# A change to a kernel

A Trainium2 kernel in raw Bass for eight cores. Each change is traced through the code before it is run; then its result is given, and at the end why.

## The inputs

From the reference program:

~~~python
D_MODEL = 2048
BATCH = 8
SEQ = 2048
DEPTH = 1
N_META = 16
POOL_WIDTH = D_MODEL // 2
POOL_WINDOWS = (2, 4, 8, 16)
N_POOL_GROUPS = len(POOL_WINDOWS)
POOL_GROUP_DIM = POOL_WIDTH // N_POOL_GROUPS
CONV_WIDTH = D_MODEL // 2
CONV_KERNEL = 31
D_FF = 4 * D_MODEL
IN_COLS = POOL_WIDTH + 2 * CONV_WIDTH + 2 * D_MODEL
RMS_EPS = 1e-6
LN_EPS = 1e-5
def setup_inputs(seed: int = 0) -> dict:
    key = jax.random.key(seed)
    ks = jax.random.split(key, 24)
    f32 = jnp.float32
    n = lambda k, shape, s: jax.random.normal(k, shape, f32) * s
    gain = lambda k, shape: 1.0 + 0.05 * jax.random.normal(k, shape, f32)
    return {
        "x": jax.random.normal(ks[0], (BATCH, SEQ, D_MODEL), f32),
        "meta": n(ks[1], (N_META, D_MODEL), 1.0),
        "g_pre_mix": gain(ks[2], (DEPTH, D_MODEL)),
        "w_in": n(ks[3], (DEPTH, D_MODEL, IN_COLS), D_MODEL ** -0.5),
        "w_pool_grp": n(ks[4], (DEPTH, N_POOL_GROUPS, POOL_GROUP_DIM, POOL_GROUP_DIM), POOL_GROUP_DIM ** -0.5),
        "pool_scale": gain(ks[5], (DEPTH, POOL_WIDTH)),
        "w_pool_out": n(ks[6], (DEPTH, POOL_WIDTH, D_MODEL), POOL_WIDTH ** -0.5),
        "w_dw": n(ks[7], (DEPTH, CONV_KERNEL, CONV_WIDTH), CONV_KERNEL ** -0.5),
        "b_dw": n(ks[8], (DEPTH, CONV_WIDTH), 0.02),
        "conv_ln_g": gain(ks[9], (DEPTH, CONV_WIDTH)),
        "conv_ln_b": n(ks[10], (DEPTH, CONV_WIDTH), 0.02),
        "w_conv_out": n(ks[11], (DEPTH, CONV_WIDTH, D_MODEL), CONV_WIDTH ** -0.5),
        "w_o": n(ks[12], (DEPTH, D_MODEL, D_MODEL), D_MODEL ** -0.5),
        "g_post_mix": gain(ks[13], (DEPTH, D_MODEL)),
        "g_pre_mlp": gain(ks[14], (DEPTH, D_MODEL)),
        "w_up": n(ks[15], (DEPTH, D_MODEL, D_FF), D_MODEL ** -0.5),
        "w_down": n(ks[16], (DEPTH, D_FF, D_MODEL), D_FF ** -0.5),
        "g_post_mlp": gain(ks[17], (DEPTH, D_MODEL)),
    }
~~~

## The kernel

This version passes the check below. Parts that the changes do not touch are left out, as marked.

~~~python
import contextlib
import itertools
import numpy as np
import concourse.bass as bass
import concourse.mybir as mybir
# ... lines 6 to 11 stand in the diff
D = 2048
SEQ = 2048
NMETA = 16
CW = 1024
KCONV = 31
TP = 1024
NPASS = SEQ // TP
RMS_EPS = 1e-6
# ... lines 20 to 23 left out
class Counts:
    def __init__(self):
        self.now = {}
        self.value = {}
        self.strict = False
    def restart(self, strict):
        self.now = {}
        self.strict = strict
    def up(self, sem, *step):
        n = self.now.get(sem, 0) + 1
        self.now[sem] = n
        assert self.value.setdefault((sem,) + step, n) == n, (sem, step)
        return 1
    def at(self, sem, *step):
        if self.strict:
            return self.value[(sem,) + step]
        return self.value.get((sem,) + step, 1)
class Dry:
    def then_inc(self, sem, n):
        return self
    def wait_ge(self, sem, n):
        return self
    def step(self, *a, **k):
# ... lines 47 to 49 left out
def build_program():
    nc = bass.Bass("TRN2", target_bir_lowering=False, dynamic_dma_scratch_size=DMA_SCRATCH)
    def din(name, shape):
        return nc.dram_tensor(name, list(shape), F32, kind="ExternalInput").ap()
# ... lines 54 to 61 left out
    w_up_d = din("w_up", [32, 128, 4096])
    w_dn_d = din("w_dn", [32, 128, 4096])
    out_d = nc.dram_tensor("out", [16, 128, SEQ], F32, kind="ExternalOutput").ap()
    h_d = nc.dram_tensor("h_keep", [16, 128, SEQ], F32, kind="Internal").ap()
# ... lines 66 to 72 stand in the diff
    ptr = [SB_BASE]
    def room(nbytes):
        at = ptr[0]
        ptr[0] += (nbytes + 31) // 32 * 32
        return at
    cst = sb(room(344 * 4), [128, 344], F32, "cst")
    wdw = cst[:, 0:248]
    gpm, gpl, gqm, gql = (cst[:, 248 + 16 * i:264 + 16 * i] for i in range(4))
    psc, bdw, lng, lnb = (cst[:, 312 + 8 * i:320 + 8 * i] for i in range(4))
    ones_f = sb(room(512), [128, 128], F32, "ones")
    eps = sb(room(12), [128, 3], F32, "eps")
    halo_z = sb(room(480), [128, 8, 15], F32, "haloz")
    halo_a = sb(room(480), [128, 8, 30], BF16, "haloa")
    wgrp = sb(room(4096), [128, 4, 2, 256], BF16, "wgrp")
    R0 = room(4 * 8192)
    U0 = room(32768)
    F0 = room(65536)
    H0 = room(32768)
    A0 = room(8 * 1056 * 2)
    P0 = room(16384)
# ... lines 93 to 100 stand in the diff
    gsb = [sb(F0 + 32768 * h + 16384, [128, 16, 512], BF16, f"gsb{h}") for h in range(2)]
    hid = sb(H0, [128, 16, TP], BF16, "hid")
    cc = sb(H0, [128, 8, TP], F32, "cc")
    pB = [[sb(H0 + 4096 * j + 2048 * h, [128, 512], BF16, f"pB{j}_{h}") for j in range(8)] for h in range(2)]
    hsq = sb(H0, [128, 8, 512], F32, "hsq")
    vst = sb(H0 + 16384, [128, 2, TP], F32, "vst")
    sgst = sb(H0 + 24576, [128, 2, TP], F32, "sgst")
    aa = sb(A0, [128, 8, 1056], BF16, "aa")
    pA = sb(P0, [128, 8, TP], BF16, "pA")
    def piece(i, name):
        return sb(S0 + 2048 * i, [128, 512], F32, name)
    acs, acq = piece(0, "acs"), piece(1, "acq")
    csq = [piece(2 + i, f"csq{i}") for i in range(2)]
    sa = [[sb(U0 + 16384 * (1 - h) + 2048 * i, [128, 512], F32, f"sa{h}{i}") for i in range(8)] for h in range(2)]
    idle = piece(4, "idle")
    tb = [piece(6 + i, f"tb{i}") for i in range(2)]
# ... lines 117 to 122 stand in the diff
    x_r = [accY, accH]
    n_r = [r_o, piece(9, "rn1")]
    i_r = [r_o, piece(7, "ri1")]
    xsq0 = [accY, accH]
    metaT = sb(S0 + 2048, [128, 16, 16], F32, "metaT")
    msq = sb(S0 + 3072, [128, 16, 16], F32, "msq")
    vm = sb(S0, [128, 8, 16], F32, "vm")
# ... lines 130 to 143 left out
    IN_AT = {"z": 0, "v": 4, "g": 8, "ga": 12, "gb": 20}
    RAW, NEXT = FRONT[:3], FRONT[3:6]
    SUMS_AT, ROOT_AT = (15, 2), (15, 3)
    SQUARES_AT = {(3, 3): (0, 1), (8, 3): (2, 3), (12, 0): (4, 5), (15, 0): (6, 7)}
# ... lines 148 to 162 stand in the diff
        for h in range(2):
            for og in range(4):
                ahead += [(("po", s, h, og), w_half_d[og]), (("co", s, h, og), w_half_d[4 + og])]
            if h == 0:
                ahead += [(("wo", s, 0, t), w_half_d[8 + t]) for t in range(8)]
# ... lines 168 to 179 stand in the diff
            after_pool[tile_no["wo", s, 1, t]] = s
    def cols(s, h):
        return slice(s * TP + h * 512, s * TP + h * 512 + 512)
    def groups(s):
        if s + 1 < NPASS:
            return [(0, 0, 512), (1, 0, 512)]
        return [(0, 0, 512), (1, 0, 256), (1, 256, 256)]
    LAST = NPASS - 1
    T = Counts()
    BK = {}
    with contextlib.ExitStack() as es:
        def semaphore(name):
            return es.enter_context(nc.semaphore("s_" + name))
        mm_done, act_done, dve_done = semaphore("mm_done"), semaphore("act_done"), semaphore("dve_done")
        tile_in = [semaphore(f"tile{i}") for i in range(8)]
# ... lines 195 to 201 left out
        h_kept = [semaphore(f"h_kept{i}") for i in range(2)]
# ... lines 203 to 206 left out
        def bank_of(*step):
            return banks[BK.get(step, 0)]
# ... lines 209 to 212 left out
        def tensor(e):
# ... lines 214 to 222 left out
            def next_bank(step, by):
                i = ring[0] % 6
                ring[0] += 1
                return take(i, step, by)
            def arrive(name):
                i = tile_no[name]
                e.wait_ge(tile_in[slot_of[i]], 16 * slot_use[i])
                return slots[slot_of[i]]
            def leave(name):
                T.value[("mm", "tile", tile_no[name])] = T.now["mm"]
            def group(step, by, w, n, c0, nk, rhs, pace=None, cols_n=512):
                bk = next_bank(step, by)
                for k in range(nk):
                    if pace is not None:
                        pace(k)
                    inst = e.matmul(bk[:, 0:cols_n], lhsT=w[:, k * n + c0:k * n + c0 + 128], rhs=rhs(k), start=(k == 0),
                                    stop=(k == nk - 1))
                inst.then_inc(mm_done, T.up("mm", *step))
            def raw_tile(kind, h, w):
                steps = [(kind, 0, oc, h) for oc in range(2)]
                bks = [next_bank(step, "act" if h == 1 and kind != "z" else "dve") for step in steps]
                for k in range(16):
# ... lines 245 to 248 left out
                    for oc in range(2):
                        inst = e.matmul(bks[oc], lhsT=w[:, k * 256 + oc * 128:k * 256 + oc * 128 + 128], rhs=raw[:, k, :],
# ... lines 251 to 253 left out
            def meta_group(kind, j, w, c0, i):
                step = ("m" + kind, j)
                bk = take(6 + i, step, "act")
# ... lines 257 to 260 left out
            def ones_sum(step, acc, by, bk=6, n=512, c0=0):
                b = take(bk, step, by)
                e.matmul(b[:, c0:c0 + n], lhsT=ones_f, rhs=acc, start=True, stop=True).then_inc(
                    mm_done, T.up("mm", *step))
# ... lines 265 to 284 left out
            for s in range(NPASS):
# ... lines 286 to 313 left out
                def group_maps():
                    if s == 0:
                        e.wait_ge(wgrp_in, 16)
                    for g in range(4):
                        e.wait_ge(dve_done, T.at("dve", "dsb", s, 2 * g + 1))
                        for h in range(2):
                            for dj in range(2):
                                bk = next_bank(("grp", s, 2 * g + dj, h), "act")
                                for kc in range(2):
                                    inst = e.matmul(bk, lhsT=wgrp[:, g, kc, dj * 128:(dj + 1) * 128],
# ... lines 324 to 349 left out
                def convolved(h, pr):
                    w = arrive(("co", s, h, pr // 2))
                    for j in (2 * pr, 2 * pr + 1):
                        pace = None
                        if j == 0:
                            pace = lambda k: e.wait_ge(act_done, T.at("act", "pB", s, h, k))
# ... lines 356 to 358 left out
                def out_tile(h, t):
                    w = arrive(("wo", s, h, t))
                    for oc in range(2):
                        pace = None
                        if t == 0 and oc == 0:
                            pace = lambda k: e.wait_ge(dve_done, T.at("dve", "m", s, h, k))
# ... lines 365 to 383 left out
                def up_tile(q, t, halves):
                    w = arrive(("up", s, q, t))
                    for oc in range(2):
                        for h in halves:
                            pace = None
                            if q == 0 and t == 0 and oc == 0:
                                pace = lambda k: e.wait_ge(act_done, T.at("act", "u2", s, h, k))
                            group(("up", s, q, 2 * t + oc, h), "act", w, 256, oc * 128, 16, lambda k: U[:, h, k, :], pace)
                            if q == 0 and t == 0 and oc == 0 and h == 0:
                                e.wait_ge(dve_done, T.at("dve", "ay", s, 1, 15))
# ... lines 394 to 437 stand in the diff
                            e.wait_ge(dve_done, T.at("dve", "af", s, g - 1, 15))
                            ones_sum(("NF", s, g - 1), (accY, accH)[h0][:, d0:d0 + n0], "act", 6, n0)
            last = len(groups(LAST)) - 1
            h, c0, n = groups(LAST)[last]
            e.wait_ge(dve_done, T.at("dve", "af", LAST, last, 15))
            ones_sum(("NF", LAST, last), (accY, accH)[h][:, c0:c0 + n], "act", 6, n)
        def scalar(e):
            def root(step, dst, n=512, bias=eps[:, 0:1]):
                e.wait_ge(mm_done, T.at("mm", *step))
                e.activation(out=dst, in_=bank_of(*step)[:, 0:n], func=AF.Sqrt, scale=1.0 / D,
                             bias=bias).then_inc(act_done, T.up("act", *step))
            def x_square(h, k):
# ... lines 450 to 456 left out
                e.activation(out=dst, in_=F[:, h, k, :], func=AF.Square).then_inc(act_done, T.up("act", "q0", h, k))
            e.wait_ge(dve_done, T.at("dve", "consts"))
            e.wait_ge(cst_in, 16)
            def raw_u(k):
                e.activation(out=raw[:, k, :], in_=F[:, 0, k, :], func=AF.Copy, scale=gpm[:, k:k + 1]).then_inc(
# ... lines 462 to 471 left out
            e.activation(out=msq, in_=metaT, func=AF.Square).then_inc(act_done, T.up("act", "msq"))
            def in_evict(kind, s, j, h):
                e.wait_ge(mm_done, T.at("mm", kind, s, j, h))
                bk = bank_of(kind, s, j, h)
                half = slice(h * 512, (h + 1) * 512)
                if kind == "v":
                    if j >= 2:
                        e.wait_ge(dve_done, T.at("dve", "glu", s, j - 2))
                    e.activation(out=vst[:, j % 2, half], in_=bk, func=AF.Copy).then_inc(
# ... lines 481 to 505 left out
            def meta_evict(kind, j):
                e.wait_ge(mm_done, T.at("mm", "m" + kind, j))
                bk = bank_of("m" + kind, j)
# ... lines 509 to 531 left out
            def ln_silu(s, h, j):
                e.wait_ge(dve_done, T.at("dve", "lnscale", s, h, j))
                e.activation(out=pB[h][j], in_=cc[:, j, h * 512:(h + 1) * 512], func=AF.Silu, scale=lng[:, j:j + 1],
                             bias=lnb[:, j:j + 1]).then_inc(act_done, T.up("act", "pB", s, h, j))
            n_hq = 0
            for s in range(NPASS):
                def first_tap(j):
                    e.wait_ge(dve_done, T.at("dve", "ahalo", s, j if j < 4 else 7))
                    e.activation(out=cc[:, j, :], in_=aa[:, j, 0:TP], func=AF.Identity,
                                 scale=wdw[:, j * KCONV:j * KCONV + 1], bias=bdw[:, j:j + 1]).then_inc(
# ... lines 542 to 590 left out
                for kind, t in FRONT[6 if s == 0 else 0:]:
# ... lines 592 to 594 left out
                    for oc in range(2):
                        for h in range(2):
                            in_evict(kind, s, 2 * t + oc, h)
                            if gate:
                                at = (n_gate, 2 * oc + h)
                                for j in SQUARES_AT.get(at, ()):
                                    conv_square(s, 0, j)
                                if at == ROOT_AT:
                                    ln_root(s, 0)
                    if s == 0 and kind in ("v", "g", "z"):
# ... lines 605 to 611 stand in the diff
                    if (kind, t) == ("z", 3):
                        first_tap(2)
                        first_tap(3)
                    if gate and n_gate in (4, 6):
# ... lines 616 to 623 left out
                def y_evict(h, oc):
                    e.wait_ge(mm_done, T.at("mm", "y", s, h, oc))
                    if oc == 0:
                        e.wait_ge(dve_done, T.at("dve", "m", s, h, 15))
                    bk = bank_of("y", s, h, oc)
                    e.activation(out=F[:, h, oc, :], in_=bk, func=AF.Copy).then_inc(act_done, T.up("act", "yc", s, h, oc))
                    e.activation(out=bk, in_=bk, func=AF.Square).then_inc(act_done, T.up("act", "yq", s, h, oc))
                def mlp_in(h, k):
# ... lines 632 to 634 left out
                    e.activation(out=U[:, h, k, :], in_=F[:, h, k, :], func=AF.Copy, scale=gpl[:, k:k + 1]).then_inc(
                        act_done, T.up("act", "u2", s, h, k))
                def h_square(h, k, n):
                    if k == 0:
                        if h == 0:
                            e.wait_ge(mm_done, T.at("mm", "NO", s, 1))
                    elif n >= 3:
                        e.wait_ge(dve_done, T.at("dve", "hqn", s, n - 3))
                    e.activation(out=(accY, accH)[h] if k == 0 else hqs[n % 3], in_=F[:, h, k, :],
                                 func=AF.Square).then_inc(act_done, T.up("act", "hq", s, h, k))
                def relu(q, jj, h, n):
                    e.wait_ge(mm_done, T.at("mm", "up", s, q, jj, h))
                    if n >= NRS:
                        e.wait_ge(dve_done, T.at("dve", "rs", s, n - NRS))
                    e.activation(out=rs[n % NRS], in_=bank_of("up", s, q, jj, h), func=AF.Relu).then_inc(
                        act_done, T.up("act", "up", s, q, jj, h))
# ... lines 651 to 681 left out
                for i in range(16):
                    relu(0, i, 1, n)
                    n += 1
                    for c in range(2):
                        h_square(i // 8, 2 * (i % 8) + c, nq)
# ... lines 687 to 710 stand in the diff
                        for i in range(32):
                            h, k = i // 16, i % 16
                            r = rowX_no(s + 1, h, k)
                            e.wait_ge(rowX_in[r % 3], 16 * (r // 3 + 1))
                            if i > 0:
                                e.wait_ge(dve_done, T.at("dve", "a1", s + 1, (i - 1) // 16, (i - 1) % 16))
                            e.activation(out=banks[7], in_=rowX[r % 3], func=AF.Square).then_inc(
                                act_done, T.up("act", "q1", s + 1, h, k))
                for g, (h, c0, w) in enumerate(groups(s)):
                    for oc in range(16):
                        part = F[:, h, oc, c0:c0 + w]
                        e.wait_ge(dve_done, T.at("dve", "dn3", s, g, oc, "sum"))
                        e.activation(out=bank_of("dn3", s, g, oc)[:, 0:w], in_=part, func=AF.Square).then_inc(
                            act_done, T.up("act", "fq", s, g, oc))
                        if s == LAST:
                            e.activation(out=part, in_=part, func=AF.Copy, scale=gql[:, oc:oc + 1]).then_inc(
# ... lines 727 to 736 stand in the diff
            def inverse(r, *step):
                e.wait_ge(act_done, T.at("act", *step))
                e.reciprocal(out=r, in_=r).then_inc(dve_done, T.up("dve", "inv", *step))
                e.wait_ge(dve_done, T.at("dve", "inv", *step))
            e.memset(ones_f, 1.0)
            e.memset(eps[:, 0:1], RMS_EPS)
            e.memset(eps[:, 1:2], LN_EPS)
            e.memset(eps[:, 2:3], 4.0 * RMS_EPS ** 1.5)
            e.memset(halo_a, 0.0).then_inc(dve_done, T.up("dve", "consts"))
            def raw_u(k):
                e.wait_ge(x1_in[k // 4], 16)
                if k == 0:
                    e.wait_ge(mm_done, T.at("mm", "v", 0, 1, 0))
                e.tensor_scalar(out=raw[:, k, :], in0=F[:, 1, k, :], scalar1=gpm[:, k:k + 1], scalar2=None,
                                op0=ALU.mult).then_inc(dve_done, T.up("dve", "ux", 1, k))
            def x_sum(h, k):
                acc = xsq0[h]
# ... lines 754 to 757 left out
            def scaled(h, k):
                e.scalar_tensor_tensor(out=U[:, h, k, :], in0=F[:, h, k, :], scalar=gpm[:, k:k + 1], in1=i_r[h],
                                       op0=ALU.mult, op1=ALU.mult).then_inc(dve_done, T.up("dve", "u", 0, h, k))
            def raw_evict(kind, h):
                half = slice(h * 512, (h + 1) * 512)
                for j in range(2):
                    e.wait_ge(mm_done, T.at("mm", kind, 0, j, h))
# ... lines 765 to 769 left out
                    e.tensor_tensor(out=out, in0=bank_of(kind, 0, j, h), in1=i_r[h], op=ALU.mult).then_inc(
                        dve_done, T.up("dve", kind, 0, j, h))
            def raw_scaled(kind):
                held = vst if kind == "v" else sgst
                for j in range(2):
                    e.wait_ge(act_done, T.at("act", kind, 0, j, 1))
                    e.tensor_tensor(out=held[:, j, 512:1024], in0=held[:, j, 512:1024], in1=i_r[1], op=ALU.mult).then_inc(
# ... lines 777 to 827 left out
            for s in range(NPASS):
# ... lines 829 to 879 left out
                        e.wait_ge(mm_done, T.at("mm", "tile", tile_no["gb", 0, 2]))
# ... lines 881 to 972 left out
                def square_hid(q, jj, h, n):
                    e.wait_ge(act_done, T.at("act", "up", s, q, jj, h))
                    e.tensor_tensor(out=hid[:, jj, h * 512:(h + 1) * 512], in0=rs[n % NRS], in1=rs[n % NRS],
                                    op=ALU.mult).then_inc(dve_done, T.up("dve", "hid", s, q, jj, h))
                    T.value[("dve", "rs", s, n)] = T.now.get("dve", 1)
# ... lines 978 to 1009 left out
                ahead = 12
# ... lines 1011 to 1071 left out
                for i in range(16):
                    square_hid(0, i, 1, n)
                    n += 1
                    for c in range(2):
                        h, k = i // 8, 2 * (i % 8) + c
# ... lines 1077 to 1096 stand in the diff
                                    acc = x_r[hh]
                                    e.wait_ge(act_done, T.at("act", "q1", s + 1, hh, k))
                                    if k == 0:
                                        e.tensor_copy(out=acc, in_=banks[7]).then_inc(
                                            dve_done, T.up("dve", "a1", s + 1, hh, 0))
                                    else:
                                        add(acc, banks[7], acc, "a1", s + 1, hh, k)
                def f_sum(g, oc):
                    h, c0, w = groups(s)[g]
                    acc = (accY, accH)[h][:, c0:c0 + w]
# ... lines 1107 to 1113 stand in the diff
                    r = rowV_no("U", s + 1, h, k)
                    e.wait_ge(rowV_in[r % 6], 16 * (r // 6 + 1))
                    e.scalar_tensor_tensor(out=U[:, h, k, :], in0=rowV[r % 6], scalar=gpm[:, k:k + 1],
                                           in1=n_r[h], op0=ALU.mult, op1=ALU.mult).then_inc(
                        dve_done, T.up("dve", "u", s + 1, h, k))
                for g, (h, c0, w) in enumerate(groups(s)):
                    for oc in range(17):
                        if oc < 16:
                            part = F[:, h, oc, c0:c0 + w]
                            e.wait_ge(mm_done, T.at("mm", "dn3", s, g, oc))
# ... lines 1124 to 1129 left out
                        if g > 0 and oc == 2:
                            h0, d0, w0 = groups(s)[g - 1]
# ... lines 1132 to 1139 left out
            last = len(groups(LAST)) - 1
            h, c0, w = groups(LAST)[last]
# ... lines 1142 to 1144 left out
        def gpsimd(e):
            for i, src in enumerate(tiles):
# ... lines 1147 to 1150 left out
                if i == tile_no["po", 0, 0, 0]:
                    e.wait_ge(halved, 16 * len(HALVED))
                if slot_before[i] is not None:
                    e.wait_ge(mm_done, T.at("mm", "tile", slot_before[i]))
                if i in after_conv:
                    for j in (4, 5, 6, 7):
# ... lines 1157 to 1163 stand in the diff
            e.dma_start(out=cst, in_=cst_d).then_inc(cst_in, 16)
            for g in range(8):
                e.dma_start(out=F[:, 0, 2 * g:2 * g + 2, :],
                            in_=x_d[2 * g:2 * g + 2].rearrange("k p t -> p k t")[:, :, cols(0, 0)]).then_inc(x0_in[g], 16)
            e.dma_start(out=metaT.rearrange("p k t -> p (k t)"), in_=meta_d).then_inc(meta_in, 16)
            e.wait_ge(tile_in[6], 16)
# ... lines 1170 to 1172 left out
            def keep_out(s, h, g):
                e.wait_ge(dve_done, T.at("dve", "fin", s, h, 4 * g + 3))
                e.dma_start(out=out_d[4 * g:4 * g + 4].rearrange("k p t -> p k t")[:, :, cols(s, h)],
                            in_=F[:, h, 4 * g:4 * g + 4, :]).then_inc(out_kept[h], 16)
# ... lines 1177 to 1181 left out
            def row_v(kind, s, h, k):
# ... lines 1183 to 1189 left out
                src = x_d if kind == "U" else h_d
                e.dma_start(out=rowV[n % 6], in_=src[k][:, cols(s, h)]).then_inc(rowV_in[n % 6], 16)
            for s in range(NPASS):
                e.wait_ge(mm_done, T.at("mm", "yb", s, 0, 15))
# ... lines 1194 to 1197 left out
                e.wait_ge(mm_done, T.at("mm", "yb", s, 1, 15))
# ... lines 1199 to 1204 left out
                e.dma_start(out=h_d.rearrange("k p t -> p k t")[:, :, cols(s, 0)], in_=F[:, 0, :, :]).then_inc(
                    h_kept[0], 16)
                e.wait_ge(dve_done, T.at("dve", "h", s, 1, 15))
# ... lines 1208 to 1218 stand in the diff
                    for h in range(2):
                        for k in range(16):
                            row_v("H", s, h, k)
# ... lines 1222 to 1228 stand in the diff
                    rowU_in[i], 16)
            for i in range(4):
                last_rows(0, i)
            for g, (h, c0, w) in enumerate(groups(LAST)):
                for i in range(4):
                    e.wait_ge(dve_done, T.at("dve", "fin", LAST, g, i))
                    at = LAST * TP + h * 512 + c0
                    e.dma_start(out=out_d[4 * i:4 * i + 4].rearrange("k p t -> p k t")[:, :, at:at + w],
                                in_=F[:, h, 4 * i:4 * i + 4, c0:c0 + w]).then_inc(out_kept[h], 16)
                    if h == 0:
                        last_rows(1, i)
            e.wait_ge(out_kept[0], 64 * NPASS)
            e.wait_ge(out_kept[1], 64 * NPASS + 64)
# ... lines 1242 to 1259 left out
        return np.asarray(v, dtype=np.float32).reshape(n, 128).T
# ... lines 1261 to 1265 left out
        np.asarray(w_dw, dtype=np.float32)[0].T.reshape(8, 128, KCONV).transpose(1, 0, 2).reshape(128, 8 * KCONV),
        chan(np.asarray(g_pre_mix)[0], 16), chan(np.asarray(g_pre_mlp)[0], 16), chan(np.asarray(g_post_mix)[0], 16),
        chan(np.asarray(g_post_mlp)[0], 16), chan(np.asarray(pool_scale)[0], 8), chan(np.asarray(b_dw)[0], 8),
        chan(np.asarray(conv_ln_g)[0], 8), chan(np.asarray(conv_ln_b)[0], 8)], axis=1)
# ... lines 1270 to 1290 left out
~~~

## The check

Each version is built for the chip and then run in the instruction-level simulator with its race detector on. The run must end, and the outputs must be finite and agree with the reference within bounds. A version can fail by a data race, a semaphore race, a deadlock, NaN or inf, wrong values, a read of memory that it has not written, or a refusal by the build. The simulator fills memory that was never written with NaN and refuses most reads of bytes that still belong to an earlier tile. The race detector takes semaphore waits and drains, with what follows from them, as order. Queue order serves between TensorE's matmuls and transposes, except in the row-tile case below; on another engine it does not order a compute instruction's write after an earlier compute instruction's read, whatever the distance. It also counts as data races, when nothing orders them, two engines on one PSUM bank and 32-partition quadrant, reads included; two matmuls from different row tiles of one tiling mode into one bank and quadrant; and two Pool instructions in which different Q7 cores both read or both write the same 16 partitions, the cores being counted from each operand's start partition. A wait on an engine's compute instruction covers its earlier compute instructions. Most reads of SBUF or PSUM bytes last written under another tensor's name are refused, padding included.

## Change 1, to the kernel above

~~~diff
--- before.py
+++ after.py
@@ -6,6 +6,7 @@
 from concourse.bass_utils import run_bass_kernel_spmd
 F32 = mybir.dt.float32
 BF16 = mybir.dt.bfloat16
+F16 = mybir.dt.float16
 AF = mybir.ActivationFunctionType
 ALU = mybir.AluOpType
 AX = mybir.AxisListType
@@ -66,7 +67,7 @@
     w_half_d = nc.dram_tensor("w_half", [16, 128, 4096], BF16, kind="Internal").ap()
     cnt = [0]
     def sb(off, shape, dt, name):
-        nbytes = int(np.prod(shape[1:])) * (2 if dt == BF16 else 4)
+        nbytes = int(np.prod(shape[1:])) * (4 if dt == F32 else 2)
         cnt[0] += 1
         assert off + nbytes <= SB_END, (name, off, nbytes)
         return nc.alloc_sbuf_tensor_at(f"{name}_{cnt[0]}", list(shape), dt, offset=off).ap()
@@ -93,8 +94,12 @@
     S0 = room(22528)
     SLOT_AT = [R0 + 8192 * i for i in range(4)] + [A0, A0 + 8192, P0, P0 + 8192]
     slots = [sb(SLOT_AT[i], [128, 4096], BF16, f"slot{i}") for i in range(8)]
+    slots_up = [sb(SLOT_AT[i], [128, 16, 256], F16, f"slotup{i}") for i in range(4)]
     U = sb(U0, [128, 2, 16, 512], BF16, "u")
     raw = sb(A0, [128, 16, 512], BF16, "raw")
+    un = sb(U0, [128, 2, 16, 512], F16, "un")
+    sm1, sm2, sm4 = (sb(A0 + 8192 * i, [128, 8, 512], F16, f"sm{i}") for i in range(3))
+    wsum = [sb(at, [128, 3, 8, 128], F16, "wsum") for at in (A0 + 24576, S0 + 4096)]
     F = sb(F0, [128, 2, 16, 512], F32, "f")
     zx = [sb(F0 + 4160 * i, [128, 1040], F32, f"zx{i}") for i in range(4)]
     gsa = [sb(F0 + 32768 * h, [128, 16, 512], BF16, f"gsa{h}") for h in range(2)]
@@ -117,6 +122,9 @@
     pt = [sb(S0 + 8192 + 4160 * i, [128, 1040], F32, f"pt{i}") for i in range(2)]
     accY, accH, r_o = piece(8, "accY"), piece(9, "accH"), piece(10, "ro")
     e4 = [piece(i, f"e4{i}") for i in range(2)]
+    r_h = [piece(i, f"rh{i}") for i in range(2)]
+    snap = [piece(i, f"snap{i}") for i in (5, 6, 7)] + [sb(A0 + 30720, [128, 512], F32, "snapx")] + [
+        piece(i, f"snap{i}") for i in (0, 1)]
     hqs = [piece(2 + i, f"hqs{i}") for i in range(3)]
     NRS = 3
     rs = [piece(5 + i, f"rs{i}") for i in range(NRS)]
@@ -148,15 +156,17 @@
     AHEAD = 3
     tiles, tile_no, slot_of, slot_use, slot_before = [], {}, [], [], []
     users = [[] for _ in range(8)]
+    tile_to = []
     def add_tile(name, src, slot):
         i = len(tiles)
+        tile_to.append(slots_up[slot].rearrange("p k c -> p (k c)") if name[0] == "up" and name[2] > 0 else slots[slot])
         tile_no[name] = i
         tiles.append(src)
         slot_of.append(slot)
         slot_before.append(users[slot][-1] if users[slot] else None)
         users[slot].append(i)
         slot_use.append(len(users[slot]))
-    after_conv, after_pool = {}, {}
+    after_conv, after_pool, after_sums = {}, {}, {}
     HALVED = [w_po_d[i] for i in range(4)] + [w_co_d[i] for i in range(4)] + [w_o_d[i] for i in range(8)]
     for s in range(NPASS):
         ahead = [((kind, s, t), w_in_d[IN_AT[kind] + t]) for kind, t in FRONT]
@@ -168,12 +178,16 @@
         ring = itertools.cycle(range(4))
         for i, (name, src) in enumerate(ahead):
             add_tile(name, src, i + 2 if s == 0 and i in (4, 5) else next(ring))
-        back = [(("wo", s, 1, t), w_half_d[8 + t]) for t in range(8)]
+        for t in range(8):
+            add_tile(("wo", s, 1, t), w_half_d[8 + t], t)
         for q in range(4):
-            back += [(("up", s, q, t), w_up_d[q * 8 + t]) for t in range(8)]
-            back += [(("dn", s, q, t), w_dn_d[q * 8 + t]) for t in range(8)]
-        for i, (name, src) in enumerate(back):
-            add_tile(name, src, i % 8)
+            for t in range(8):
+                add_tile(("up", s, q, t), w_up_d[q * 8 + t], t if q == 0 else t % 4)
+            for t in range(8):
+                add_tile(("dn", s, q, t), w_dn_d[q * 8 + t], t if q == 3 else t % 4)
+            if q == 3:
+                for t in range(4, 8):
+                    after_sums[tile_no["dn", s, 3, t]] = s
         for t in (4, 5):
             after_conv[tile_no["wo", s, 1, t]] = s
         for t in (6, 7):
@@ -394,44 +408,81 @@
                                 ones_sum(("NO", s, 1), accY, "act")
                     if 1 in halves:
                         leave(("up", s, q, t))
-                def dn_tile(q, t, halves):
+                def dn_first(q, steps, w):
+                    at = [next_bank(step, "dve") for step, oc, h in steps]
+                    for k0, k1 in ((0, 14), (14, 16)):
+                        for bk, (step, oc, h) in zip(at, steps):
+                            for k in range(k0, k1):
+                                e.wait_ge(act_done, T.at("act", "hid", s, q, k, h))
+                                inst = e.matmul(bk, lhsT=w[:, k * 256 + oc * 128:k * 256 + oc * 128 + 128],
+                                                rhs=hid[:, k, h * 512:(h + 1) * 512], start=(k == 0), stop=(k == 15))
+                            if k1 == 16:
+                                inst.then_inc(mm_done, T.up("mm", *step))
+                def dn_tile(q, t):
                     w = arrive(("dn", s, q, t))
-                    for oc in range(2):
-                        for h in halves:
-                            pace = None
+                    if t == 0 and q > 0:
+                        dn_first(q, [(("dn", s, q, oc, h), oc, h) for oc in range(2) for h in range(2)], w)
+                    else:
+                        for oc in range(2):
+                            for h in range(2):
+                                pace = None
+                                if t == 0 and oc == 0:
+                                    pace = lambda k: e.wait_ge(dve_done, T.at("dve", "hid", s, q, k, h))
+                                group(("dn", s, q, 2 * t + oc, h), "dve", w, 256, oc * 128, 16,
+                                      lambda k: hid[:, k, h * 512:(h + 1) * 512], pace)
                             if t == 0 and oc == 0:
-                                pace = lambda k: e.wait_ge(dve_done, T.at("dve", "hid", s, q, k, h))
-                            group(("dn", s, q, 2 * t + oc, h), "act" if q == 0 else "dve", w, 256, oc * 128, 16,
-                                  lambda k: hid[:, k, h * 512:(h + 1) * 512], pace)
+                                e.wait_ge(dve_done, T.at("dve", "ah", s, 1, 15))
+                                ones_sum(("NH", s, 0), accY, "act")
+                                ones_sum(("NH", s, 1), accH, "act", 7)
                     leave(("dn", s, q, t))
+                def product(step, by, rhs, w):
+                    bk = next_bank(step, by)
+                    for k in range(8):
+                        inst = e.matmul(bk, lhsT=w(k), rhs=rhs(k), start=(k == 0), stop=(k == 7))
+                    inst.then_inc(mm_done, T.up("mm", *step))
+                def seven(q):
+                    for t in range(8):
+                        arrive(("up", s, q, t))
+                        w, ws = slots_up[t % 4], wsum[t % 2]
+                        if q == 1 and t == 0:
+                            e.wait_ge(dve_done, T.at("dve", "un", s, 1, 15))
+                        product(("p1", s, q, t), "act", lambda k: un[:, 0, k, :], lambda k: w[:, k, 0:128])
+                        product(("p2", s, q, t), "dve", lambda k: un[:, 0, 8 + k, :], lambda k: w[:, 8 + k, 0:128])
+                        e.wait_ge(dve_done, T.at("dve", "wsum1", s, q, t))
+                        product(("p6", s, q, t), "dve", lambda k: sm2[:, k, :], lambda k: ws[:, 1, k, :])
+                        e.wait_ge(dve_done, T.at("dve", "wsum2", s, q, t))
+                        product(("p7", s, q, t), "dve", lambda k: un[:, 1, k, :], lambda k: w[:, k, 128:256])
+                        product(("p5", s, q, t), "dve", lambda k: sm1[:, k, :], lambda k: ws[:, 0, k, :])
+                        product(("p3", s, q, t), "dve", lambda k: sm4[:, k, :], lambda k: w[:, 8 + k, 128:256])
+                        e.wait_ge(dve_done, T.at("dve", "wsum3", s, q, t))
+                        product(("p4", s, q, t), "dve", lambda k: un[:, 1, 8 + k, :], lambda k: ws[:, 2, k, :])
+                        leave(("up", s, q, t))
+                        if q == 2 and t == 0 and s + 1 < NPASS:
+                            e.wait_ge(dve_done, T.at("dve", "a1", s + 1, 1, 15))
+                            ones_sum(("N1", s + 1, 0), accY, "act")
+                            ones_sum(("N1", s + 1, 1), accH, "act")
                 for q in range(4):
                     if q == 0:
                         for h in range(2):
                             for t in range(8):
                                 up_tile(0, t, (h,))
                     else:
-                        for t in range(8):
-                            up_tile(q, t, (0, 1))
-                            if q == 1 and t == 0:
-                                e.wait_ge(dve_done, T.at("dve", "ah", s, 1, 15))
-                                ones_sum(("NH", s, 0), accY, "act")
-                                ones_sum(("NH", s, 1), accH, "act", 7)
-                            if q == 2 and t == 0 and s + 1 < NPASS:
-                                e.wait_ge(dve_done, T.at("dve", "a1", s + 1, 1, 15))
-                                ones_sum(("N1", s + 1, 0), accY, "act")
-                                ones_sum(("N1", s + 1, 1), accH, "act")
+                        seven(q)
                     if q < 3:
                         for t in range(8):
-                            dn_tile(q, t, (0, 1))
+                            dn_tile(q, t)
                 for g, (h, c0, n) in enumerate(groups(s)):
                     for t in range(8):
                         w = arrive(("dn", s, 3, t))
-                        for oc in range(2):
-                            pace = None
-                            if t == 0 and oc == 0 and c0 == 0:
-                                pace = lambda k: e.wait_ge(dve_done, T.at("dve", "hid", s, 3, k, h))
-                            group(("dn3", s, g, 2 * t + oc), "dve", w, 256, oc * 128, 16,
-                                  lambda k: hid[:, k, h * 512 + c0:h * 512 + c0 + n], pace, n)
+                        if t == 0 and g == 0:
+                            dn_first(3, [(("dn3", s, g, oc), oc, 0) for oc in range(2)], w)
+                        else:
+                            for oc in range(2):
+                                pace = None
+                                if t == 0 and oc == 0 and c0 == 0:
+                                    pace = lambda k: e.wait_ge(act_done, T.at("act", "hid", s, 3, k, h))
+                                group(("dn3", s, g, 2 * t + oc), "dve", w, 256, oc * 128, 16,
+                                      lambda k: hid[:, k, h * 512 + c0:h * 512 + c0 + n], pace, n)
                         leave(("dn", s, 3, t))
                         if t == 0 and g > 0:
                             h0, d0, n0 = groups(s)[g - 1]
@@ -605,7 +656,7 @@
                         for oc in range(2):
                             meta_evict(kind, 2 * t + oc)
                     if s > 0 and (kind, t) == ("v", 0):
-                        root(("NF", s - 1, 1), e4[1], bias=0.0)
+                        root(("NF", s - 1, 1), e4[1])
                     if s > 0 and (kind, t) == ("z", 1):
                         first_tap(0)
                         first_tap(1)
@@ -687,24 +738,30 @@
                         if 2 * (i % 8) + c > 0:
                             nq += 1
                 for h in range(2):
-                    e.wait_ge(h_kept[h], 16 * (s + 1))
-                for oc in range(16):
-                    for h in range(2):
-                        e.wait_ge(mm_done, T.at("mm", "dn", s, 0, oc, h))
-                        e.activation(out=F[:, h, oc, :], in_=bank_of("dn", s, 0, oc, h), func=AF.Copy).then_inc(
-                            act_done, T.up("act", "dn", s, 0, oc, h))
+                    root(("NH", s, h), r_h[h])
+                e.wait_ge(dve_done, T.at("dve", "dn", s, 0, 15, 1))
+                def relu_square(q, t, oc, h, n):
+                    j = 2 * t + oc
+                    e.wait_ge(dve_done, T.at("dve", "up", s, q, j, h))
+                    e.activation(out=snap[n % 6], in_=snap[n % 6], func=AF.Relu).then_inc(
+                        act_done, T.up("act", "relu", s, q, j, h))
+                    e.wait_ge(act_done, T.at("act", "relu", s, q, j, h))
+                    e.activation(out=hid[:, j, h * 512:(h + 1) * 512], in_=snap[n % 6], func=AF.Square).then_inc(
+                        act_done, T.up("act", "hid", s, q, j, h))
+                    T.value[("act", "snap", s, n)] = T.now["act"]
                 for q in range(1, 4):
-                    for jj in range(16):
-                        for h in range(2):
-                            relu(q, jj, h, n)
-                            n += 1
-                        if q == 1 and jj == 1:
-                            for h in range(2):
-                                e.wait_ge(mm_done, T.at("mm", "NH", s, h))
-                                e.activation(out=e4[h], in_=bank_of("NH", s, h), func=AF.Square,
-                                             scale=4.0 * RMS_EPS ** 0.5 / D, bias=eps[:, 2:3]).then_inc(
-                                    act_done, T.up("act", "NH", s, h))
-                        if q == 2 and jj == 1 and s + 1 < NPASS:
+                    for t in range(8):
+                        n = ((q - 1) * 8 + t) * 4
+                        e.wait_ge(mm_done, T.at("mm", "p1", s, q, t))
+                        if n >= 6:
+                            e.wait_ge(act_done, T.at("act", "snap", s, n - 6))
+                        e.activation(out=snap[n % 6], in_=bank_of("p1", s, q, t), func=AF.Copy).then_inc(
+                            act_done, T.up("act", "p1", s, q, t))
+                        relu_square(q, t, 0, 0, n + 1)
+                        relu_square(q, t, 1, 1, n + 3)
+                        relu_square(q, t, 1, 0, n)
+                        relu_square(q, t, 0, 1, n + 2)
+                        if q == 2 and t == 1 and s + 1 < NPASS:
                             root(("N1", s + 1, 0), n_r[0])
                             root(("N1", s + 1, 1), n_r[1])
                     if q == 1 and s + 1 < NPASS:
@@ -727,10 +784,10 @@
                                 act_done, T.up("act", "fg", s, g, oc))
                         if g > 0 and oc == 1:
                             h0, d0, w0 = groups(s)[g - 1]
-                            root(("NF", s, g - 1), e4[h0][:, d0:d0 + w0], w0, bias=0.0)
+                            root(("NF", s, g - 1), e4[h0][:, d0:d0 + w0], w0)
             last = len(groups(LAST)) - 1
             h, c0, w = groups(LAST)[last]
-            root(("NF", LAST, last), e4[h][:, c0:c0 + w], w, bias=0.0)
+            root(("NF", LAST, last), e4[h][:, c0:c0 + w], w)
         def vector(e):
             def add(out, a, b, *step):
                 return e.tensor_tensor(out=out, in0=a, in1=b, op=ALU.add).then_inc(dve_done, T.up("dve", *step))
@@ -1077,20 +1134,109 @@
                         if k > 0:
                             h_sum(h, k, nq)
                             nq += 1
+                for h in range(2):
+                    inverse(r_h[h], "NH", s, h)
+                r_2 = [accY, accH]
+                for h in range(2):
+                    e.tensor_tensor(out=r_2[h], in0=r_h[h], in1=r_h[h], op=ALU.mult).then_inc(
+                        dve_done, T.up("dve", "r2", s, h))
+                def unit(h, k):
+                    if h == 0 and k == 0:
+                        e.wait_ge(mm_done, T.at("mm", "up", s, 0, 15, 1))
+                    e.scalar_tensor_tensor(out=un[:, h, k, :], in0=F[:, h, k, :], scalar=gpl[:, k:k + 1], in1=r_h[h],
+                                           op0=ALU.mult, op1=ALU.mult).then_inc(dve_done, T.up("dve", "un", s, h, k))
+                def tok_sums(k):
+                    e.wait_ge(dve_done, T.at("dve", "un", s, 1, 8 + k))
+                    e.tensor_tensor(out=sm1[:, k, :], in0=un[:, 1, k, :], in1=un[:, 1, 8 + k, :], op=ALU.add).then_inc(
+                        dve_done, T.up("dve", "sm1", s, k))
+                    e.wait_ge(dve_done, T.at("dve", "sm1", s, k))
+                    e.tensor_tensor(out=sm2[:, k, :], in0=sm1[:, k, :], in1=un[:, 0, k, :], op=ALU.subtract).then_inc(
+                        dve_done, T.up("dve", "sm2", s, k))
+                    e.tensor_tensor(out=un[:, 1, k, :], in0=un[:, 0, k, :], in1=un[:, 1, k, :], op=ALU.subtract).then_inc(
+                        dve_done, T.up("dve", "sm3", s, k))
+                    e.wait_ge(dve_done, T.at("dve", "sm2", s, k))
+                    e.tensor_tensor(out=sm4[:, k, :], in0=un[:, 0, 8 + k, :], in1=sm2[:, k, :], op=ALU.subtract).then_inc(
+                        dve_done, T.up("dve", "sm4", s, k))
+                def w_sum(q, t, i):
+                    w, to = slots_up[t % 4], wsum[t % 2]
+                    b11, b12, b21, b22 = w[:, 0:8, 0:128], w[:, 0:8, 128:256], w[:, 8:16, 0:128], w[:, 8:16, 128:256]
+                    if i == 0:
+                        n = tile_no["up", s, q, t]
+                        e.wait_ge(tile_in[slot_of[n]], 16 * slot_use[n])
+                        if t >= 2:
+                            e.wait_ge(mm_done, T.at("mm", "p4", s, q, t - 2))
+                        elif q > 1:
+                            e.wait_ge(mm_done, T.at("mm", "p4", s, q - 1, t + 6))
+                    elif i != 2:
+                        e.wait_ge(dve_done, T.at("dve", f"wsum{i // 2}", s, q, t))
+                    out, a, b = ((to[:, 0], b12, b11), (to[:, 1], b22, to[:, 0]), (b12, b22, b12), (to[:, 2], b21, to[:, 1]))[i]
+                    e.tensor_tensor(out=out, in0=a, in1=b, op=ALU.subtract).then_inc(
+                        dve_done, T.up("dve", f"wsum{i}", s, q, t))
+                def plus(to, a, read, q, t, *step):
+                    e.wait_ge(mm_done, T.at("mm", read, s, q, t))
+                    add(to, bank_of(read, s, q, t), a, *step)
+                def combine(q, t, ahead):
+                    n = ((q - 1) * 8 + t) * 4
+                    low, c11, high, c22 = (snap[(n + i) % 6] for i in range(4))
+                    e.wait_ge(act_done, T.at("act", "p1", s, q, t))
+                    plus(c11, low, "p2", q, t, "up", s, q, 2 * t, 0)
+                    T.value[("dve", "p2", s, q, t)] = T.now.get("dve", 1)
+                    if ahead:
+                        w_sum(q, t + 1, 0)
+                    e.wait_ge(dve_done, T.at("dve", "up", s, q, 2 * t, 0))
+                    plus(low, low, "p6", q, t, "p6", s, q, t)
+                    if ahead:
+                        w_sum(q, t + 1, 1)
+                    e.wait_ge(dve_done, T.at("dve", "p6", s, q, t))
+                    if n >= 4:
+                        e.wait_ge(act_done, T.at("act", "snap", s, n - 4))
+                    plus(high, low, "p7", q, t, "p7", s, q, t)
+                    if ahead:
+                        w_sum(q, t + 1, 2)
+                    e.wait_ge(dve_done, T.at("dve", "p7", s, q, t))
+                    plus(low, low, "p5", q, t, "low", s, q, t)
+                    if n >= 4:
+                        e.wait_ge(act_done, T.at("act", "snap", s, n - 3))
+                    plus(c22, high, "p5", q, t, "up", s, q, 2 * t + 1, 1)
+                    T.value[("dve", "p5", s, q, t)] = T.now.get("dve", 1)
+                    if ahead:
+                        w_sum(q, t + 1, 3)
+                    e.wait_ge(dve_done, T.at("dve", "low", s, q, t))
+                    plus(low, low, "p3", q, t, "up", s, q, 2 * t + 1, 0)
+                    T.value[("dve", "p3", s, q, t)] = T.now.get("dve", 1)
+                    e.wait_ge(dve_done, T.at("dve", "up", s, q, 2 * t + 1, 1))
+                    plus(high, high, "p4", q, t, "up", s, q, 2 * t, 1)
+                    T.value[("dve", "p4", s, q, t)] = T.now.get("dve", 1)
+                for oc in range(16):
+                    for k in (2 * oc, 2 * oc + 1):
+                        if k < 16:
+                            unit(0, k)
+                            unit(1, k)
+                    for h in range(2):
+                        if oc == 0:
+                            e.wait_ge(h_kept[h], 16 * (s + 1))
+                            e.wait_ge(dve_done, T.at("dve", "r2", s, h))
+                        e.wait_ge(mm_done, T.at("mm", "dn", s, 0, oc, h))
+                        e.wait_ge(dve_done, T.at("dve", "un", s, h, oc))
+                        e.tensor_tensor(out=F[:, h, oc, :], in0=bank_of("dn", s, 0, oc, h), in1=r_2[h],
+                                        op=ALU.mult).then_inc(dve_done, T.up("dve", "dn", s, 0, oc, h))
+                    if oc >= 8:
+                        tok_sums(oc - 8)
                 for q in range(1, 4):
-                    for jj in range(16):
-                        for h in range(2):
-                            square_hid(q, jj, h, n)
-                            n += 1
-                        if q == 2 and jj == 2 and s + 1 < NPASS:
+                    for i in range(4):
+                        w_sum(q, 0, i)
+                    for t in range(8):
+                        if q == 1 and t == 0:
+                            e.wait_ge(dve_done, T.at("dve", "sm4", s, 7))
+                        combine(q, t, t < 7)
+                        if q == 2 and t == 1 and s + 1 < NPASS:
                             inverse(n_r[0], "N1", s + 1, 0)
                             inverse(n_r[1], "N1", s + 1, 1)
                     if q < 3:
                         for oc in range(16):
                             for h in range(2):
                                 e.wait_ge(mm_done, T.at("mm", "dn", s, q, oc, h))
-                                if q > 0:
-                                    add(F[:, h, oc, :], bank_of("dn", s, q, oc, h), F[:, h, oc, :], "dn", s, q, oc, h)
+                                add(F[:, h, oc, :], bank_of("dn", s, q, oc, h), F[:, h, oc, :], "dn", s, q, oc, h)
                                 if q == 1 and s + 1 < NPASS:
                                     i = oc * 2 + h
                                     hh, k = i // 16, i % 16
@@ -1107,7 +1253,11 @@
                     e.wait_ge(act_done, T.at("act", "fq", s, g, oc))
                     if oc > 0:
                         e.wait_ge(dve_done, T.at("dve", "af", s, g, oc - 1))
-                    add(acc, bank_of("dn3", s, g, oc)[:, 0:w], e4[h][:, c0:c0 + w] if oc == 0 else acc, "af", s, g, oc)
+                    if oc == 0:
+                        e.tensor_copy(out=acc, in_=bank_of("dn3", s, g, oc)[:, 0:w]).then_inc(
+                            dve_done, T.up("dve", "af", s, g, oc))
+                    else:
+                        add(acc, bank_of("dn3", s, g, oc)[:, 0:w], acc, "af", s, g, oc)
                     T.value[("dve", "dn3", s, g, oc)] = T.now.get("dve", 1)
                 def next_u(i):
                     h, k = i // 16, i % 16
@@ -1157,7 +1307,9 @@
                         e.wait_ge(dve_done, T.at("dve", "tap", after_conv[i], j, 1, KCONV - 1))
                 if i in after_pool:
                     e.wait_ge(mm_done, T.at("mm", "ya", after_pool[i], 1, 15))
-                e.dma_start(out=slots[slot_of[i]], in_=src).then_inc(tile_in[slot_of[i]], 16)
+                if i in after_sums:
+                    e.wait_ge(act_done, T.at("act", "hid", after_sums[i], 3, 14, 1))
+                e.dma_start(out=tile_to[i], in_=src).then_inc(tile_in[slot_of[i]], 16)
                 if 8 <= i < 8 + len(HALVED):
                     e.dma_start(out=w_half_d[i - 8], in_=HALVED[i - 8]).then_inc(halved, 16)
         def sync(e):
@@ -1208,11 +1360,11 @@
                 e.dma_start(out=h_d.rearrange("k p t -> p k t")[:, :, cols(s, 1)], in_=F[:, 1, :, :]).then_inc(
                     h_kept[1], 16)
                 if s < LAST:
-                    e.wait_ge(dve_done, T.at("dve", "ah", s, 1, 15))
+                    e.wait_ge(mm_done, T.at("mm", "p4", s, 1, 7))
                     for h in range(2):
                         for k in range(16):
                             row_x(s + 1, h, k)
-                    e.wait_ge(dve_done, T.at("dve", "hid", s, 3, 15, 1))
+                    e.wait_ge(act_done, T.at("act", "hid", s, 3, 14, 1))
                     for h in range(2):
                         for k in range(16):
                             row_v("U", s + 1, h, k)
@@ -1222,7 +1374,7 @@
                             if k % 4 == 3 and k > 3:
                                 keep_out(s, h, k // 4 - 1)
                         keep_out(s, h, 3)
-            e.wait_ge(mm_done, T.at("mm", "up", LAST, 3, 15, 1))
+            e.wait_ge(mm_done, T.at("mm", "p4", LAST, 3, 7))
             def last_rows(h, i):
                 e.dma_start(out=rowU[:, 4 * i:4 * i + 4, :],
                             in_=h_d[4 * i:4 * i + 4].rearrange("k p t -> p k t")[:, :, cols(LAST, h)]).then_inc(
~~~

### Trace

1. The diff in order:
   - F16 is added, and `sb` counts 2 bytes for it.
   - New tensors: `slots_up` (slots 0-3), `un` at U0, `sm1/2/4` at A0, two `wsum`, `r_h` and six `snap`.
   - `tile_to` and `after_sums` appear; up tiles with q>0 and dn tiles with q<3 use slots t%4.
   - TensorE: `dn_first` and `seven` (seven products) are new, and the NH sums move into dn q=0.
   - ScalarE: `root` of NH, `relu_square` and `root` of N1 at t==1; the NF roots take eps.
   - VectorE: `unit`, `tok_sums`, `w_sum`, `combine`, and dn q=0 scaled by `r_2`.
   - The first `af` becomes a copy, the DMA waits are renamed, and the gpsimd writes `tile_to[i]`.

2. Space. A0 has 16896 bytes and P0 16384, so A0 runs to +33280.
   - The three `sm` are 8·512·2 = 8192 bytes each and end at 24576. `wsum[0]` is 3·8·128·2 = 6144 bytes and ends at 30720. `snapx` ends at 32768. All fit.
   - `wsum[1]` is S0+4096..10240, pieces 2-4. `snap` has pieces 5, 6, 7, 0, 1, and `r_h` has pieces 0, 1.
   - `un` is 32768 bytes, exactly U0.

3. Is the algebra right? Take A11=un[0,0:8], A12=un[0,8:16], A21 and A22 from half 1.
   - sm1=A21+A22, sm2=sm1-A11, the un[1] overwrite is A11-A21, and sm4=A12-sm2.
   - Weights: T1=b12-b11, T2=b22-T1, b12 becomes b22-b12, and the last is b21-T2.
   - C11=p1+p2. C22=p1+p6+p7+p5. C12 (oc 1, h 0)=p1+p6+p5+p3. C21 (oc 0, h 1)=p1+p6+p7+p4, with the sign already in b21-T2.
   - These are the Winograd forms. q=0 uses unscaled `U`, so its down product times r² matches. The values hold.

4. Can `w_sum` 2 overwrite b12 while sum 0 still reads it? i=2 has no wait, but i=1 waited for `wsum0` just before on the same engine, so that read is over. i=3 waits for `wsum1`. TensorE p7 waits for `wsum2`, and p4 for `wsum3`. The refill of slot t%4 waits for `leave`, placed after p4. Closed.

5. `snap` reuse. At q=1,t=0, n=0: low 0, c11 1, high 2, c22 3. At t=1, n=4: 4, 5, 0, 1; high needs `("snap", 0)` and c22 needs snap 1, both waited for. At t=2, n=8: low is snap[2], waiting on snap 2; c11 is snap[3], whose use n=3 is covered because VectorE waits for act p1 at t=2, issued after all of t=0. Pieces 0 and 1 held `r_h`; ScalarE writes snap[4] only after `("dve","dn",s,0,15,1)`, past every `unit`. Closed.

6. `un` over `U`: `unit(0,0)` waits for mm `up s,0,15,1`, the last read of U. The F overwrite waits for `h_kept` and for `un(h,oc)`; at oc=7 units 14 and 15 have been issued, so every later oc finds its unit issued. `sm1` also follows that mm wait, so slots 4-7 are free. The gpsimd fills slots 4-7 again only after act hid 3,14,1, the last activation of its q. Closed.

7. NH in dn q=0: TensorE issues (oc 0, h 0) and (oc 0, h 1), waits for `ah s,1,15`, then uses bank 6 and bank 7. VectorE reaches that `ah` without any dn result. ScalarE comes to `root(("NH",s,h))` after its relus, and VectorE inverts next. The two sums have different banks, so neither waits on the other's root. Closed.

8. The N1 sums at s=0, q=2. TensorE, after tile t=0:
   `ones_sum(("N1", s + 1, 0), accY, "act")`
   `ones_sum(("N1", s + 1, 1), accH, "act")`
   Both use the default `bk=6`. Does the second need the first to be consumed? `b = take(bk, step, by)` names the consumer. The body of `take` is left out, but the change stores `T.value[("dve", "p2", s, q, t)]` and its like, keys in just the form (by,)+step, and ring banks get their reuse wait only through `take`. So the second sum waits for `("act","N1",1,0)`, which is produced only by `root(("N1", s + 1, 0), n_r[0])`.

9. When does ScalarE reach that root? The printed code places it under `if q == 2 and t == 1 and s + 1 < NPASS`, at the end of trip t=1. That trip starts with `e.wait_ge(mm_done, T.at("mm", "p1", s, q, t))` for p1(0,2,1). TensorE issues p1(0,2,1) in the next trip of `seven(2)`, behind the second `ones_sum`.
   - TensorE: stopped at N1(1,1), waiting for ScalarE's root of N1(1,0).
   - ScalarE: stopped at p1(0,2,1), which TensorE has not issued.
   - VectorE: `combine(2,0)` can finish, then `combine(2,1)` waits for act p1(0,2,1). It cannot help.
   The cycle is closed on every schedule.

10. Did the old placement have it? There the root came after jj==1, whose relus need only up tile t=0, and TensorE had issued that whole tile before the two sums. So the old root ran between them. In the new form t counts tiles, and t==1 needs one tile more. If `take` held no wait, the second sum would write bank 6 before ScalarE had read it. So no reading of the hidden body makes this place sound.

11. Is anything met earlier? In q=1, seven products run on six ring banks: p4 takes p1's bank, freed by the ScalarE copy, and the next p1 takes p2's, freed by c11. In dn q=1, `dn_first` takes four banks and waits per k for act hid, all issued before ScalarE's q1 squares. row_x waits for p4(1,7), the last read of `wsum[1]`; where rowX lies is left out. hid of q=2 is written only after p1(0,2,0), issued behind dn q=1. Nothing earlier fails in the printed lines.

12. Forecast: the build's count asserts see consistent counts, so the run starts and goes through q=1 of pass 0. It then should stop at q=2 with TensorE waiting on bank 6 and ScalarE waiting on p1 of tile 1. This is certain given a `take` that guards its bank; a race is the lesser alternative.

Verdict before the run: it deadlocks (chance of passing: 4 in 100).

### Result

The version deadlocked.

~~~text
DeadlockException: Deadlock detected!
simulate(): machine quiescent with 5 timeline(s) still parked — deadlock:
  Core 0: ACT waits for PE, PE waits for ACT.
  Core 0: ACT is stuck at I-17800 (EventSemaphore, just before kernel.py:758): s_mm_done (Sem100) is 419 and must be >= 421. PE I-6272 (Matmult, kernel.py:277) would add 1, but comes 1 instruction after I-6271, where PE is stuck; 750 more instructions would add to it.
  Core 0: PE is stuck at I-6271 (EventSemaphore, just before kernel.py:277): s_act_done (Sem101) is 521 and must be >= 531. ACT I-17802 (Activation, kernel.py:758) would add 1, but comes 2 instructions after I-17800, where ACT is stuck; 819 more instructions would add to it.
  Core 0: DVE is stuck at I-21803 (EventSemaphore, just before kernel.py:793): s_act_done (Sem101) is 521 and must be >= 522. ACT I-17802 (Activation, kernel.py:758) would add 1, but comes 2 instructions after I-17800, where ACT is stuck; 819 more instructions would add to it.
  Core 0: PL is stuck at I-25706 (EventSemaphore, just before kernel.py:1312): s_mm_done (Sem100) is 419 and must be >= 427. PE I-6272 (Matmult, kernel.py:277) would add 1, but comes 1 instruction after I-6271, where PE is stuck; 750 more instructions would add to it.
  Core 0: SP is stuck at I-26166 (EventSemaphore, just before kernel.py:1343): s_act_done (Sem101) is 521 and must be >= 658. ACT I-17802 (Activation, kernel.py:758) would add 1, but comes 2 instructions after I-17800, where ACT is stuck; 819 more instructions would add to it.
~~~

## Trying a fix

Step 9 found it: PE, at 521 of 531 on s_act_done, needs the N1(1,0) root; ACT, at 419 of 421 on s_mm_done, needs p1(0,2,1), queued behind the second sum. The roots must follow tile 0, as step 10 says of the old order.

~~~diff
--- before.py
+++ after.py
@@ -762,5 +762,5 @@
                         relu_square(q, t, 1, 0, n)
                         relu_square(q, t, 0, 1, n + 2)
-                        if q == 2 and t == 1 and s + 1 < NPASS:
+                        if q == 2 and t == 0 and s + 1 < NPASS:
                             root(("N1", s + 1, 0), n_r[0])
                             root(("N1", s + 1, 1), n_r[1])
~~~

With `t == 0` ScalarE runs both roots after activations that need only tile 0's products, all issued before the sums. The first root frees bank 6, the second sum follows, then its root, then p1 of tile 1. VectorE's inverses stay later, at `t == 1`. No space changes, and the recorded counts follow the new order. The main risk is a second fault in q=2, q=3 or pass 1, which the first run never reached. Chance of passing: 82 in 100.

The patched version passed the check.

The run confirms that the cycle is gone and shows no later fault; the patched version was not run on a chip. The patch cures the fault and keeps the seven products. TensorE now holds tile 1 until ScalarE has finished tile 0 and its first root. "must follow tile 0" is too strong: a separate bank for the second sum, as `NH` has, is another place to mend. "never reached" is wrong for q=2: tile 0 had run.

## Why change 1 failed

The rule comes from the code: a bank's next user waits for its last consumer, so that consumer may not stand behind work that TensorE issues after the next use. Before the change the root came after `jj == 1`, which needed tile 0 alone. The body of `take` is not printed, but the message shows its guard: ACT stands at 521, and the copy of p1(0,2,1), the eight activations of `relu_square` and then the N1(1,0) root bring it to the 531 that PE waits for.

The Trainium skill's page on debugging hangs lists unsatisfiable semaphore waits as a cause, so a chip would hang too (not run).

The trace in hindsight. Steps 8 and 9 decided it and step 10 explained why the old place worked. Step 8 inferred the guard inside `take` from keys such as `T.value[("dve", "p2", s, q, t)]`; PE's wait for 531 confirms it, and so settles step 12's lesser alternative of a race.

Step 11 has one fault:
- "the last read of `wsum[1]`": `p4` at q=1, t=7 is the last only of q=1; q=2 and q=3 read it again at odd t.

That step also left open where rowX lies. The patched version passed, so its placement caused no fault that the check finds.

To carry over. When a consumer on another engine moves to a later loop trip, check that the producer can issue everything that trip needs while the PSUM bank is unread, above all when a second sum uses the same bank.
